# A change to a kernel

A Trainium2 kernel in raw Bass. Each change is traced through the code before it is run; then its result is given, and at the end why.

## The inputs

From the reference program:

~~~python
D_MODEL = 2048
BATCH = 1
SEQ = 512
DEPTH = 1
D_MIX = D_MODEL
W_POOL = D_MIX // 4
W_CONV = D_MIX // 4
W_DSA = D_MIX // 4
W_NSA = D_MIX - W_POOL - W_CONV - W_DSA
HEAD_DIM = 128
POOL_WINDOWS = (2, 4, 8, 16)
N_POOL_GROUPS = len(POOL_WINDOWS)
POOL_GROUP = W_POOL // N_POOL_GROUPS
CONV_WIDTH = 31
DSA_HEADS = W_DSA // HEAD_DIM
IDX_HEADS = 8
IDX_DIM = 64
DSA_TOPK_MAX = 256
NSA_HEADS = W_NSA // HEAD_DIM
NSA_CMP_BLOCK = 32
NSA_CMP_STRIDE = 16
NSA_SEL_BLOCK = 64
NSA_SEL_TOPK = 16
NSA_WINDOW = 512
Q_BLOCK = 128
D_FF = ((8 * D_MODEL + 3 * 256 - 1) // (3 * 256)) * 256
DN_ALPHA = (2 * DEPTH) ** 0.25
DN_BETA = (8 * DEPTH) ** -0.25
ATTN_SCALE = HEAD_DIM ** -0.5
IDX_SCALE = (IDX_HEADS * IDX_DIM) ** -0.5
IN_SIZES = (
    W_POOL,
    W_CONV, W_CONV,
    W_DSA, HEAD_DIM, HEAD_DIM,
    IDX_HEADS * IDX_DIM, IDX_DIM, IDX_HEADS,
    W_NSA,
    HEAD_DIM, HEAD_DIM,
    HEAD_DIM, HEAD_DIM,
    HEAD_DIM, HEAD_DIM,
    NSA_HEADS * 3,
)
def setup_inputs(seed: int = 0) -> dict:
    key = jax.random.key(seed)
    ks = jax.random.split(key, 24)
    L = DEPTH
    def nrm(k, shape, scale):
        return jax.random.normal(k, shape, jnp.float32) * scale
    return {
        'x': nrm(ks[0], (BATCH, SEQ, D_MODEL), 1.0),
        'w_in': nrm(ks[1], (L, D_MODEL, D_IN), D_MODEL ** -0.5),
        'w_out': nrm(ks[2], (L, D_MIX, D_MODEL), D_MIX ** -0.5 * DN_BETA),
        'pool_w': nrm(ks[3], (L, N_POOL_GROUPS, POOL_GROUP, POOL_GROUP), POOL_GROUP ** -0.5),
        'pool_scale': 1.0 + nrm(ks[4], (L, W_POOL), 0.1),
        'conv_w': nrm(ks[5], (L, CONV_WIDTH, W_CONV), CONV_WIDTH ** -0.5),
        'conv_b': nrm(ks[6], (L, W_CONV), 0.02),
        'conv_ln_g': 1.0 + nrm(ks[7], (L, W_CONV), 0.05),
        'conv_ln_b': nrm(ks[8], (L, W_CONV), 0.02),
        'conv_pw_w': nrm(ks[9], (L, W_CONV, W_CONV), W_CONV ** -0.5),
        'conv_pw_b': nrm(ks[10], (L, W_CONV), 0.02),
        'cmp_pos_k': nrm(ks[11], (L, NSA_CMP_BLOCK, HEAD_DIM), 0.1),
        'cmp_pos_v': nrm(ks[12], (L, NSA_CMP_BLOCK, HEAD_DIM), 0.1),
        'cmp_k_w1': nrm(ks[13], (L, NSA_CMP_BLOCK * HEAD_DIM, HEAD_DIM), (NSA_CMP_BLOCK * HEAD_DIM) ** -0.5),
        'cmp_k_w2': nrm(ks[14], (L, HEAD_DIM, HEAD_DIM), HEAD_DIM ** -0.5),
        'cmp_v_w1': nrm(ks[15], (L, NSA_CMP_BLOCK * HEAD_DIM, HEAD_DIM), (NSA_CMP_BLOCK * HEAD_DIM) ** -0.5),
        'cmp_v_w2': nrm(ks[16], (L, HEAD_DIM, HEAD_DIM), HEAD_DIM ** -0.5),
        'ln1_g': 1.0 + nrm(ks[17], (L, D_MODEL), 0.05),
        'ln1_b': nrm(ks[18], (L, D_MODEL), 0.02),
        'ln2_g': 1.0 + nrm(ks[19], (L, D_MODEL), 0.05),
        'ln2_b': nrm(ks[20], (L, D_MODEL), 0.02),
        'w_gate_up': nrm(ks[21], (L, D_MODEL, 2 * D_FF), D_MODEL ** -0.5),
        'w_down': nrm(ks[22], (L, D_FF, D_MODEL), D_FF ** -0.5 * DN_BETA),
    }
def setup_inputs(seed=0):
    import zlib
    import numpy as np
    out = dict(_drawn_inputs(seed))
    spreads = {}
    factors = {'conv_b': 8.0,
     'conv_ln_g': 6.256,
     'conv_ln_b': 24.303,
     'conv_pw_b': 8.0,
     'cmp_pos_k': 8.0,
     'cmp_pos_v': 7.445,
     'cmp_k_w1': 4.116,
     'cmp_k_w2': 4.119,
     'ln1_b': 2.731,
     'ln2_b': 2.875,
     'pool_scale': 3.813}
    for name, (base, spread) in spreads.items():
        noise = np.random.default_rng([zlib.crc32(name.encode()), seed]).standard_normal(out[name].shape)
        drawn = base * np.exp(spread * noise) if base else spread * noise
        out[name] = jnp.asarray(drawn.astype(out[name].dtype))
    for name, factor in factors.items():
        out[name] = (out[name] * factor).astype(out[name].dtype)
    return out
~~~

## The kernel

This version passes the check below. Parts that the changes do not touch are left out, as marked.

~~~python
from collections import namedtuple
from contextlib import ExitStack
import numpy as np
import concourse.bass as bass
from concourse import mybir
F32 = mybir.dt.float32
F32R = mybir.dt.float32r
ALU = mybir.AluOpType
ACT = mybir.ActivationFunctionType
AX = mybir.AxisListType
P = 128
SEQ = 512
D_MODEL = 2048
KT = D_MODEL // P
TT = SEQ // P
D_FF = 5632
HEADS = 4
IDX_HEADS, IDX_DIM = 8, 64
TOPK = min(256, SEQ // 4)
CONV_WIDTH = 31
CMP_BLOCK, CMP_STRIDE = 32, 16
N_CMP = (SEQ - CMP_BLOCK) // CMP_STRIDE + 1
N_COL = N_CMP + 1
COL_TILES = P // N_COL
ALPHA = 2.0 ** 0.25
LN_EPS = 1e-5
ATTN_SCALE = float(P) ** -0.5
IDX_SCALE = float(IDX_HEADS * IDX_DIM) ** -0.5
SLOPES_DSA = [2.0 ** -(2 * h + 1) for h in range(HEADS)]
SLOPES_NSA = [2.0 ** -(2 * h + 2) for h in range(HEADS)]
MASKED = -1e30
PICKED = -3e38
SLAB = 2048
C_POOL, C_A, C_G, C_DQ, C_IQ, C_IK, C_NQ, C_NG = 0, 512, 1024, 1536, 2304, 2816, 2888, 4168
W_IKW, W_NG = IDX_DIM + IDX_HEADS, 3 * HEADS
W_PARTS = ((0, 0, 4), (1, 0, 4), (0, 4, 8), (1, 4, 8), (0, 8, KT), (1, 8, KT))
X_PARTS = ((0, 2), (2, 4), (4, 8), (8, 12), (12, KT))
FIRST_LOADS = (("w", 0), ("x", 0), ("w", 1), ("x", 1), ("w", 2), ("w", 3), ("x", 2), ("w", 4), ("w", 5), ("x", 3), ("x", 4))
N_IDX, N_IKWG, N_CONV, N_POOL, N_QKV = 0, 4, 5, 13, 17
N_IN = 33
N_OUT = 16
FF_CHUNKS = D_FF // P
FF_GROUPS = FF_CHUNKS // 4
S_IQ, S_IKWG, S_CONV, S_SPARE, S_POOL, S_DQ, S_DK, S_DV, S_NQ = 0, 4, 5, 9, 10, 14, 18, 19, 20
S_CK, S_CV, S_SK, S_SV, S_WK, S_WV = 24, 25, 26, 27, 28, 29
N_SLOTS = 30
CONV_OUT = [S_SPARE, S_CONV, S_CONV + 1, S_CONV + 2]
CONV_BANKS = [2, 3, 4, 5]
VEC_ROWS = CONV_WIDTH + 5
V_CB, V_LG, V_LB, V_PB, V_PS = range(CONV_WIDTH, VEC_ROWS)
UNITS = [(S_DQ + h, S_DK, S_DV, SLOPES_DSA[h]) for h in range(HEADS)]
for _h in range(HEADS):
    UNITS += [(S_NQ + _h, S_SK, S_SV, SLOPES_NSA[_h]), (S_NQ + _h, S_WK, S_WV, SLOPES_NSA[_h])]
N_UNITS = len(UNITS)
N_TILES = N_UNITS * TT
SLAB_OF = {S_POOL + g: N_POOL + g for g in range(4)}
SLAB_OF.update({S_DQ + s: N_QKV + s for s in range(16)})
T_SLOTS = [S_IQ, S_IQ + 1, S_IQ + 2, S_IQ + 3, S_IKWG, S_CONV + 3, S_CONV, S_CONV + 1]
RING = len(T_SLOTS)
EARLY = 6
TURN_LAG = EARLY
WEIGH_LAG = TURN_LAG + 2
OUT_LAG = WEIGH_LAG + 1
LO_LAG = OUT_LAG + 1
X1_BANKS = [0, 1, 2, 3, 4, 5, 0, 1, 2, 3, 6, 7, 0, 1, 2, 3]
PE_BLOCKS = 2
SEL_OFF = [None, 0, 2 * P, 5 * P]
MIX_ORDER = [0, 1, 4, 5, 6, 7, 2, 3] + list(range(8, 16))
# ... lines 69 to 74 stand in the diff
PIECES = 7
LOWS = 12
Unit = namedtuple("Unit", "u q par m k")
def ff_units():
    kinds = []
    for g in range(FF_GROUPS - 1):
        kinds += [(4 * g, None), (4 * g + 1, None), (4 * g + 2, None), (None, 2 * g), (None, 2 * g + 1), (4 * g + 3, None)]
    kinds += [(FF_CHUNKS - 4, None), (FF_CHUNKS - 3, None)]
    return [Unit(u, PIECES * u, u % 2, m, k) for u, (m, k) in enumerate(kinds)]
FF_UNITS = ff_units()
TAIL_Q = PIECES * len(FF_UNITS)
N_DOWN = 2 * (FF_GROUPS - 1)
def low_count(m, part):
    last = m // 4 == FF_GROUPS - 1
    first = {"a12": 5, "a22": 6, "s21": 7, "s4": 8}[part]
    return LOWS * (m // 4) + first + (m % 4) * (2 if last else 4)
def head_of(u):
    return u if u < HEADS else HEADS + (u - HEADS) // 2
def closes_head(u):
    return u < HEADS or (u - HEADS) % 2 == 1
def build(nc, x, x_t, w_in, w_out, pool_w, pool_scale, conv_w, conv_b, conv_ln_g, conv_ln_b, conv_pw_w,
          conv_pw_b, cmp_pos_k, cmp_pos_v, cmp_k_w1, cmp_k_w2, cmp_v_w1, cmp_v_w2, ln1_g, ln1_b,
          ln2_g, ln2_b, w_gate_up, w_down, out):
    with ExitStack() as ctx:
        def sb(name, shape, dt=F32, where=ctx):
            return where.enter_context(nc.sbuf_tensor(name, shape, dt))
        def sem(name):
            return ctx.enter_context(nc.semaphore(name))
        psum = ctx.enter_context(nc.psum_tensor("psum", [P, 8, SEQ], F32))
        eps = sb("eps", [P, 1])
        std = sb("std", [P, TT])
        w_room = sb("w_room", [P, 4 * SLAB + P + SHIFT], F32R)
        w_hi, w_lo = (w_room[:, SHIFT + at:SHIFT + at + 2 * SLAB].rearrange("p (s n) -> p s n", s=2)
                      for at in (0, 2 * SLAB + P))
        act = sb("act", [P, 2, KT, SEQ], F32R)
        act_hi, act_lo = act[:, 0, :, :], act[:, 1, :, :]
        raw = sb("raw", [P, 2, SLAB])
        between = sb("between", [P, P - SHIFT])
        mixing = ExitStack()
        with mixing:
            def sbm(name, shape):
                return sb(name, shape, F32, mixing)
            proj = sbm("proj", [P, N_SLOTS, SEQ])
            dist = sbm("dist", [P, SEQ])
            sel = sbm("sel", [P, 9 * P])
            pt = sbm("pt", [P, 2, 13 * P])
            blk = sbm("blk", [P, 2, CMP_BLOCK * CMP_BLOCK])
            cmp_p = sbm("cmp_p", [P, 16 * N_COL])
            vecs = sbm("vecs", [P, 4, VEC_ROWS])
            pos = sbm("pos", [P, 2 * CMP_BLOCK])
            iwg = sbm("iwg", [P, TT, W_IKW + W_NG])
            cmp_dist = sbm("cmp_dist", [P, TT * N_COL])
            cmp_kT = sbm("cmp_kT", [P, N_COL])
            cmp_h = sbm("cmp_h", [P, 2, N_COL])
            cmp_v = sbm("cmp_v", [P, P])
            ident_sum = sbm("ident_sum", [P, N_COL])
            w2 = sbm("w2", [P, 2, P])
            inv_count = sbm("inv_count", [P, 16])
            top8 = sbm("top8", [P, 8])
            row_max = sbm("row_max", [P, RING])
            neg_max = sbm("neg_max", [P, RING])
            row_sum = sbm("row_sum", [P, RING])
            row_inv = sbm("row_inv", [P, RING])
            cmp_m = sbm("cmp_m", [P, 16])
            cmp_r = sbm("cmp_r", [P, 16])
            v1_room = sbm("v1_room", [P, SLAB])
            ident = sbm("ident", [P, P])
        feed = ExitStack()
        feed_ctx = ctx.enter_context(feed)
        acc_scope = ExitStack()
        with acc_scope:
            acc = sb("acc", [P, TT, D_MODEL], F32, acc_scope)
        nat = sb("nat", [P, 2, SEQ], F32, feed)
        hs4 = sb("hs4", [P, 2, 2, HALF_TOKS], F32R, feed)
        hs21 = sb("hs21", [P, 2, 2, SEQ], F32R, feed)
        stage = sb("stage", [P, 4, 2, SEQ], F32, feed)
        raw_c = sb("raw_c", [P, 2, GRAN], F32, feed)
        temps = sb("temps", [P, 4, HALF_TOKS], F32, feed)
        a12_scope = ExitStack()
        with a12_scope:
            a12 = sb("a12", [P, KT // 2, HALF_TOKS], F32, a12_scope)
        h01 = sb("h01", [P, 2, 2, SEQ], F32R, feed)
        a11_scope = ExitStack()
        with a11_scope:
            a11 = sb("a11", [P, KT // 2, HALF_TOKS], F32, a11_scope)
        h23 = sb("h23", [P, 2, 2, SEQ], F32R, feed)
        a2_scope = ExitStack()
        with a2_scope:
            below_s1 = sb("below_s1", [P, SHIFT], F32, a2_scope)
            s1 = sb("s1", [P, KT // 2, HALF_TOKS], F32, a2_scope)
            below_a2 = sb("below_a2", [P, SLAB], F32, a2_scope)
            a21 = sb("a21", [P, KT // 2, HALF_TOKS], F32, a2_scope)
            a22 = sb("a22", [P, KT // 2, HALF_TOKS], F32, a2_scope)
        x_room = sb("x_room", [P, 4 * SLAB + SHIFT], F32R, feed)
        xs_1, xs_2 = (x_room[:, SHIFT + at:SHIFT + at + 2 * SLAB].rearrange("p (a k n) -> p a k n", a=2, n=HALF_TOKS)
                      for at in (0, 2 * SLAB))
        first_norm = ExitStack()
        with first_norm:
            ln1_gain = sb("ln1_gain", [P, D_MODEL], F32, first_norm)
            ln1_bias = sb("ln1_bias", [P, D_MODEL], F32, first_norm)
        s4_scope = ExitStack()
        with s4_scope:
            xs_4 = sb("xs_4", [P, 2, KT // 2, HALF_TOKS], F32R, s4_scope)
        ln2_gain = sb("ln2_gain", [P, D_MODEL], F32, feed)
        ln2_bias = sb("ln2_bias", [P, D_MODEL], F32, feed)
        tail_sums = sb("tail_sums", [P, TT - 1, 4], F32, feed)
        minus_mean = sb("minus_mean", [P, TT - 1], F32, feed)
        square_sum = sb("square_sum", [P, TT - 1], F32, feed)
        gains, biases = (ln1_gain, ln2_gain), (ln1_bias, ln2_bias)
        x_raw = proj[:, 0:KT, :]
        vec_nat = sel[0:VEC_ROWS, 0:SEQ]
        pos_nat = sel[0:2 * CMP_BLOCK, SEQ:SEQ + P]
        later = cmp_p[:, 0:P]
        ones = cmp_p[:, P:2 * P]
        ik_high = blk[64:128, 0, 0:SEQ]
        relu_ring = pt[:, :, :].rearrange("p a b -> p (a b)")[:, 0:6 * SEQ].rearrange("p (r s) -> p r s", r=6)
        squares = relu_ring
        rstd_conv = proj[:, S_CONV + 3, :]
        tmp_a, tmp_b = blk[:, 0, 0:SEQ], blk[:, 0, SEQ:2 * SEQ]
        cmp_pre = proj[:, S_IKWG, 0:2 * P]
        cmp_pT = blk[:, 0, 0:SEQ]
        spare_1, spare_2 = ((x_room[:, at:at + SLAB], x_room[:, at + SLAB:at + 2 * SLAB])
                            for at in (SHIFT, SHIFT + 2 * SLAB))
        spare_4 = tuple(xs_4[:, a, :, :].rearrange("p k n -> p (k n)") for a in range(2))
        late = [(x_room[:, at:at + GRAN], x_room[:, at + GRAN:at + 2 * GRAN]) for at in range(0, 8 * GRAN, 2 * GRAN)]
        raw_slot = [raw[:, i // 2, (i % 2) * GRAN:(i % 2 + 1) * GRAN] for i in range(4)] + \
            [raw_c[:, i, :] for i in range(2)]
        def ring_hi(at):
            r = at % 4
            return w_room[:, r * GRAN:r * GRAN + GRAN]
        def ring_lo(at):
            r = at % 4
            return w_room[:, P + (4 + r) * GRAN:P + (4 + r) * GRAN + GRAN]
        def block_pair(room):
            flat = room[:, :, :, :].rearrange("p a j n -> p (a j n)")
            return tuple(flat[:, at:at + GRAN].rearrange("p (a j n) -> p a j n", a=2, j=2) for at in (0, GRAN))
        h11, hs3 = block_pair(h01)
        h12, h22 = block_pair(h23)
        x11, x12, x21, x22 = (stage[:, at, :, :] for at in range(4))
        hs2, hs1 = hs21[:, :, :, 0:HALF_TOKS], hs21[:, :, :, HALF_TOKS:SEQ]
        def h_tile(k, part, i):
# ... lines 216 to 221 stand in the diff
                     "s3": act_lo[:, 0:kh, HALF_TOKS:SEQ]}
        s_source = {"s1": s1, "s2": a22, "s4": a12, "s3": a11}
        s_temp, p5_temp, p16_temp, p167_temp = (temps[:, i, :] for i in range(4))
        g2_room = [psum[:, bank, HALF_TOKS:SEQ] for bank in (1, 6)]
        rstd_diagonal, ones_row = temps[:, 1, 0:P], temps[0:1, 1, P:2 * P]
        feed_ident, small = temps[:, 0, 0:P], temps[:, 0, P:2 * P]
        stats = small[:, 0:TT * 24].rearrange("p (i n s) -> p i n s", i=TT, n=4)
        moments = small[:, TT * 24:TT * 26].rearrange("p (i s) -> p i s", i=TT)
        rstd, shift = small[:, TT * 26:TT * 27], small[:, TT * 27:TT * 28]
        silu_g = temps[:, 2:4, :].rearrange("p a n -> p (a n)")
        r1 = [psum[:, 4 + i, 0:HALF_TOKS] for i in range(2)]
        r2, r3 = psum[:, 6, 0:HALF_TOKS], psum[:, 7, 0:HALF_TOKS]
        d1, d2, d3 = psum[:, 2:4, :], psum[:, 0:2, :], psum[:, 5:8:2, :]
        pt_flat = pt[:, :, :].rearrange("p a b -> p (a b)")
        aux_weights = {"v0": proj[:, S_IQ:S_IQ + 4, :].rearrange("p k s -> p (k s)"), "v1": v1_room[:, :],
                       "pool": pt_flat[:, 0:SEQ], "pw": pt_flat[:, SEQ:SEQ + SLAB]}
        raw_loaded = [sem(f"raw_loaded{i}") for i in range(2)]
        aux_loaded = {name: sem(f"aux_loaded_{name}") for name in aux_weights}
        aux_used = sem("aux_used")
        split_begun = sem("split_begun")
        hi_done = sem("hi_done")
        split_done = sem("split_done")
        slab_done = sem("slab_done")
        x_loaded = [sem(f"x_loaded{i}") for i in range(len(X_PARTS))]
        small_loaded = sem("small_loaded")
        const_ready = sem("const_ready")
        ident_ready = sem("ident_ready")
        xt_hi = sem("xt_hi")
        xt_lo = sem("xt_lo")
        bank_free = [sem(f"bank_free{i}") for i in range(2)]
        vec_t = sem("vec_t")
        vec_ready = sem("vec_ready")
        iwg_t = sem("iwg_t")
        iwg_ready = sem("iwg_ready")
        gates_ready = sem("gates_ready")
        ik_dup = sem("ik_dup")
        logit_done = sem("logit_done")
        relu_done = sem("relu_done")
        relu_used = sem("relu_used")
        dve = sem("dve")
        conv_out = sem("conv_out")
        channel_sum = sem("channel_sum")
        mean_done = sem("mean_done")
        centred = sem("centred")
        squared = sem("squared")
        var_done = sem("var_done")
        std_ready = sem("std_ready")
        normed = sem("normed")
        silu_ready = sem("silu_ready")
        pw_done = sem("pw_done")
        pool_in = sem("pool_in")
        pool_done = sem("pool_done")
        v_t = sem("v_t")
        v_nat = sem("v_nat")
        blk_ready = sem("blk_ready")
        cmp_pre_ready = sem("cmp_pre_ready")
        cmp_pre_t = sem("cmp_pre_t")
        gelu_ready = sem("gelu_ready")
        cmp2_done = sem("cmp2_done")
        cmp_kv = sem("cmp_kv")
        cmp_logit = sem("cmp_logit")
        cmp_shift = sem("cmp_shift")
        cmp_exp = sem("cmp_exp")
        cmp_prob = sem("cmp_prob")
        cmp_t = sem("cmp_t")
        cmp_t_ready = sem("cmp_t_ready")
        qk_done = sem("qk_done")
        scored = sem("scored")
        max_ready = sem("max_ready")
        exp_done = sem("exp_done")
        inv_ready = sem("inv_ready")
        prob_ready = sem("prob_ready")
        tr_done = sem("tr_done")
        pt_ready = sem("pt_ready")
        pv_done = sem("pv_done")
        mix_hi = sem("mix_hi")
        mix_split = sem("mix_split")
        part_loaded = [sem(f"part_loaded{i}") for i in range(len(W_PARTS))]
        part_hi = sem("part_hi")
        part_lo = sem("part_lo")
# ... lines 302 to 320 left out
        s_natural = sem("s_natural")
        s_high = sem("s_high")
# ... lines 323 to 325 left out
        lo_ready = sem("lo_ready")
# ... lines 327 to 382 left out
        def _(sp):
# ... lines 384 to 406 left out
            for n in (2, 3):
                sp.wait_ge(part_lo, n + 3)
                load(n % 2, win[:, :, C_IQ + n * P:C_IQ + (n + 1) * P], KT)
            sp.wait_ge(split_done, N_IKWG - 1)
            ikwg = raw[:, 0, 0:KT * (W_IKW + W_NG)].rearrange("p (k n) -> p k n", k=KT)
            nc.sync.dma_start(ikwg[:, :, 0:W_IKW], win[:, :, C_IK:C_IK + W_IKW]).then_inc(raw_loaded[0], 16)
            nc.sync.dma_start(ikwg[:, :, W_IKW:], win[:, :, C_NG:C_NG + W_NG]).then_inc(raw_loaded[0], 16)
            with sp.Fori(0, 4) as c:
                sp.wait_ge(split_done, 2 * c + (N_CONV - 1))
                load(1, win[:, :, bass.ds(c * P + C_G, P)], KT)
                sp.wait_ge(split_done, 2 * c + N_CONV)
                load(0, win[:, :, bass.ds(c * P + C_A, P)], KT)
            def pairs(count, first, column):
                with sp.Fori(0, count) as c:
                    sp.wait_ge(split_done, 2 * c + (first - 1))
                    load(1, win[:, :, bass.ds(c * (2 * P) + column, P)], KT)
                    sp.wait_ge(split_done, 2 * c + first)
                    load(0, win[:, :, bass.ds(c * (2 * P) + (column + P), P)], KT)
# ... lines 425 to 454 left out
            def gate_up(first, chunk):
                for u in range(2):
                    sp.wait_ge(split_done, first + (u - 1))
                    load((u + 1) % 2, wgu[:, :, bass.ds(chunk * P + u * D_FF, P)], KT)
# ... lines 459 to 474 left out
            def load_b11(un):
                load_block(un, 2 + un.par, 0, 0)
            def load_b12(un):
                load_block(un, un.par, 0, 1)
# ... lines 479 to 482 left out
            def released(un, e):
                sp.wait_ge(lo_ready, un.q + e + 1)
# ... lines 485 to 519 left out
            sp.wait_ge(lo_ready, TAIL_Q + 1)
            load_down(0, last, 6)
            sp.wait_ge(lo_ready, TAIL_Q + 2)
# ... lines 523 to 538 left out
        def _(pool):
# ... lines 540 to 585 left out
            split(0, 48, N_IKWG, KT * (W_IKW + W_NG))
# ... lines 587 to 665 left out
        def _(pe):
# ... lines 667 to 671 left out
            for _ in range(24):
                nc.tensor.transpose(psum[:, 7, 0:P], ident[:, :], ident[:, :])
            def feature_slab(bank, slot, ready, m=P):
                pe.wait_ge(split_done, ready)
                for k in range(KT):
                    cols = slice(k * m, (k + 1) * m)
                    mm = passes(psum[0:m, bank, :], w_hi[:, slot, cols], w_lo[:, slot, cols],
                                act_hi[:, k, :], act_lo[:, k, :], k == 0, k == KT - 1)
# ... lines 680 to 691 left out
            def part_slab(n, ks, done):
                pe.wait_ge(part_lo, done)
                for k in ks:
# ... lines 695 to 697 left out
                    mm = passes(psum[:, n % 2, :], w_hi[:, n % 2, cols], w_lo[:, n % 2, cols],
                                act_hi[:, k, :], act_lo[:, k, :], k == 0, k == KT - 1)
                if ks[-1] == KT - 1:
# ... lines 701 to 706 left out
            part_slab(2, range(kh, KT), 8)
# ... lines 708 to 786 left out
            def scores(g):
                q, k, _, _ = UNITS[g // TT]
# ... lines 789 to 860 left out
            def out_tile(n, part, i, slab, last=None):
                toks, out_ap = slice(i * P, (i + 1) * P), psum[:, 4 * (n % 2) + i, :]
                w_h, w_l = slab
                for k in range(4):
                    t, cols = 4 * part + k, slice(k * SEQ, (k + 1) * SEQ)
                    first_mm, last_mm = t == 0, (part == 3 if last is None else last) and k == 3
                    nc.tensor.matmul(out_ap, act_hi[:, t, toks], w_h[:, cols], start=first_mm, stop=False)
                    nc.tensor.matmul(out_ap, act_lo[:, t, toks], w_h[:, cols], start=False, stop=False)
                    mm = nc.tensor.matmul(out_ap, act_hi[:, t, toks], w_l[:, cols], start=False, stop=last_mm)
# ... lines 870 to 902 left out
                        if i == TT - 1:
                            mm.then_inc(slab_done, 1)
                        elif part == 3:
                            mm.then_inc(tile_done, 1)
            pe.wait_ge(split_done, FF0 - 3)
            for i in range(TT):
                pe.wait_ge(tile_added, TILES0 + 4 + i + 1)
                mm = out_tile(3, 0, i, ring(FF0 - 4))
            mm.then_inc(slab_done, 1)
            def turn_x1(i):
                pe.wait_ge(x1_ready[i], 1)
                pe.wait_ge(ident_ready, 2)
                for q in range(4):
                    e = 4 * i + q
                    if e in (10, 11):
                        pe.wait_ge(tile_added, TILES0 + 12 + (e - 8) + 1)
                    elif e >= 6:
                        pe.wait_ge(x1_lo, e - 5)
                    elif e >= 4:
                        pe.wait_ge(tile_added, TILES0 + 12 + (e - 4) + 1)
                    for k in range(4):
                        mm = nc.tensor.transpose(psum[:, X1_BANKS[e], k * P:(k + 1) * P],
                                                 acc[:, i, (4 * q + k) * P:(4 * q + k + 1) * P], feed_ident)
                    mm.then_inc(x1_t, 1)
            for i in range(TT):
                if i >= 2:
                    turn_x1(i - 2)
                parts = [(1, spare_2), (2, spare_1), (3, ring(FF0 - 3))]
                if i == TT - 1:
                    parts = parts[2:] + parts[:2]
                for e, (part, slab) in enumerate(parts):
                    if i == 0:
                        pe.wait_ge(split_done, FF0 - 3 + part)
                    mm = out_tile(3, part, i, slab, last=e == 2)
                    if i == TT - 1:
                        mm.then_inc(slab_done, 1)
                    elif e == 2:
                        mm.then_inc(tile_done, 1)
            for half in range(2):
                pe.wait_ge(x1_lo, 8 * half + 8)
                toks = slice(half * half_toks, (half + 1) * half_toks)
                for v in range(2):
                    u = v if half == 0 else 1 - v
                    pe.wait_ge(split_done, FF0 + 1 + u)
                    for k in range(KT):
                        cols = slice(k * P, (k + 1) * P)
                        mm = passes(psum[:, 4 + u, toks], w_hi[:, 1 - u, cols], w_lo[:, 1 - u, cols],
                                    act_hi[:, k, toks], act_lo[:, k, toks], k == 0, k == KT - 1)
                        if half == 0 and (v, k) in ((0, 1), (1, KT // 2 - 1)):
                            turn_x1(2 + v)
                    if half == 1:
                        mm.then_inc(slab_done, 1)
            pe.wait_ge(x1_kept, 4 * TT)
            for u in range(2):
                pe.wait_ge(split_done, FF0 + 3 + u)
                slab_hi, slab_lo = spare_4 if u == 0 else (w_hi[:, 1, :], w_lo[:, 1, :])
                for k in range(KT):
                    cols = slice(k * P, (k + 1) * P)
                    mm = passes(psum[:, 6 + u, :], slab_hi[:, cols], slab_lo[:, cols],
                                act_hi[:, k, :], act_lo[:, k, :], k == 0, k == KT - 1)
                mm.then_inc(slab_done, 1)
            pe.wait_ge(hid_ready, 1)
            for b in range(2):
                nc.tensor.matmul(psum[:, b, :], act_hi[:, KT // 2, 0:P], act_hi[:, KT // 2, :], start=True, stop=True)
            early, after = slice(0, HALF_TOKS), slice(HALF_TOKS, SEQ)
            def product(un, e, out_ap, mov_hi, mov_lo, opens):
                pe.wait_ge(lo_ready, un.q + e + 1)
                stat_hi, stat_lo = ring_hi(un.q + e), ring_lo(un.q + e)
                for k in range(kh):
                    cols = slice(k * P, (k + 1) * P)
                    nc.tensor.matmul(out_ap, stat_hi[:, cols], mov_hi[:, k, :], start=opens and k == 0, stop=False,
                                     skip_group_check=not opens)
                    nc.tensor.matmul(out_ap, stat_hi[:, cols], mov_lo[:, k, :], start=False, stop=False,
                                     skip_group_check=not opens)
                    mm = nc.tensor.matmul(out_ap, stat_lo[:, cols], mov_hi[:, k, :], start=False, stop=k == kh - 1,
                                          skip_group_check=not opens)
                mm.then_inc(gran_done, 1)
            def chunk(un):
                m, par, first = un.m, un.par, un.m == 0
                if m >= 2:
# ... lines 983 to 988 stand in the diff
                    pe.wait_ge(s_low, 2)
                product(un, 1, r3, s_hi["s1"], s_lo_part["s1"], True)
                pe.wait_ge(p1_seeded, m + 1)
                if first:
                    pe.wait_ge(s_low, 4)
                product(un, 2, r2, s_hi["s2"], s_lo_part["s2"], False)
                pe.wait_ge(p5_copied, m + 1)
                if first:
                    pe.wait_ge(s_low, 6)
                product(un, 3, r3, s_hi["s4"], s_lo_part["s4"], False)
                pe.wait_ge(p16_copied, m + 1)
                if first:
                    pe.wait_ge(s_low, 8)
                product(un, 4, r2, s_hi["s3"], s_lo_part["s3"], False)
                product(un, 5, r1[par], act_hi[:, kh:KT, early], act_lo[:, kh:KT, early], False)
                pe.wait_ge(p167_copied, m + 1)
                product(un, 6, r2, act_hi[:, kh:KT, after], act_lo[:, kh:KT, after], False)
            def down_product(un, e, out_ap, room, opens):
                pe.wait_ge(lo_ready, un.q + e + 1)
                w_h, w_l = ring_hi(un.q + e), ring_lo(un.q + e)
                for i in range(2):
                    toks = slice(i * P, (i + 1) * P)
                    for j in range(2):
                        cols = slice(j * SEQ, (j + 1) * SEQ)
                        nc.tensor.matmul(out_ap[:, i, :], room[:, 0, j, toks], w_h[:, cols], start=opens and j == 0,
                                         stop=False, skip_group_check=not opens)
                        nc.tensor.matmul(out_ap[:, i, :], room[:, 1, j, toks], w_h[:, cols], start=False, stop=False,
                                         skip_group_check=not opens)
                        mm = nc.tensor.matmul(out_ap[:, i, :], room[:, 0, j, toks], w_l[:, cols], start=False,
                                              stop=j == 1, skip_group_check=not opens)
                mm.then_inc(gran_done, 1)
            def down(un):
                k, g = un.k, un.k // 2
                if k % 2 == 0:
                    pe.wait_ge(hid_lo, LOWS * (g + 1))
                if k > 0:
                    pe.wait_ge(x11_copied, k)
                down_product(un, 0, d1, h11, True)
                if k % 2 == 0:
                    pe.wait_ge(c12_done, 4 * g + 4)
                    pe.wait_ge(c11_done, 4 * g + 2)
                else:
                    pe.wait_ge(x12_added, k)
                down_product(un, 1, d3, hs1, True)
                pe.wait_ge(down_seeded, k + 1)
                down_product(un, 2, d2, hs2, False)
                pe.wait_ge(x22_copied, k + 1)
                down_product(un, 3, d3, hs4, False)
                pe.wait_ge(x12_copied, k + 1)
                down_product(un, 4, d2, hs3, False)
                down_product(un, 5, d1, h12, False)
                pe.wait_ge(x22_added, k + 1)
                down_product(un, 6, d2, h22, False)
            def down_products(i, k, stat, w_h, w_l, col):
                cols, out_ap = slice(col * SEQ, (col + 1) * SEQ), psum[:, stat, :]
                nc.tensor.matmul(out_ap, h_tile(k, 0, i), w_h[:, cols], start=k == 0, stop=False)
                nc.tensor.matmul(out_ap, h_tile(k, 1, i), w_h[:, cols], start=False, stop=False)
                return nc.tensor.matmul(out_ap, h_tile(k, 0, i), w_l[:, cols], start=False, stop=k == 3)
            for un in FF_UNITS:
                if un.k is None:
                    chunk(un)
                else:
                    down(un)
            added = TILES0 + 16
            hid_last = LOWS * (FF_GROUPS - 1) + 8
            for e in range(16):
                i, n = e // 4, e % 4
                if e < 2:
                    pe.wait_ge(x21_copied, N_DOWN)
                elif e < 4:
                    pe.wait_ge(x11_copied, N_DOWN)
                elif e >= 8:
                    pe.wait_ge(tile_added, added + e - 8 + 1)
                elif e == 4:
                    pe.wait_ge(c11_done, FF_CHUNKS - 2)
                    pe.wait_ge(g2_ready, FF_CHUNKS - 2)
                    pe.wait_ge(c12_done, FF_CHUNKS - 1)
                    pe.wait_ge(h2_ready, FF_CHUNKS - 2)
                for k in range(4):
                    piece = 2 * n + k // 2
# ... lines 1069 to 1072 left out
                    if i == 0 and piece < 4:
                        pe.wait_ge(lo_ready, TAIL_Q + piece + 1)
                    elif i == 0:
                        pe.wait_ge(late_low, piece - 3)
                    w_h, w_l = late[piece - 4] if piece >= 4 else (ring_hi(TAIL_Q + piece), ring_lo(TAIL_Q + piece))
# ... lines 1078 to 1085 left out
            for _ in range(24):
# ... lines 1087 to 1093 left out
        def _(act):
# ... lines 1095 to 1097 left out
            for kind, j in FIRST_LOADS:
# ... lines 1099 to 1101 left out
                else:
                    act.wait_ge(x_loaded[j], 16)
                    for k in range(*X_PARTS[j]):
                        nc.scalar.copy(act_hi[:, k, :], x_raw[:, k, :]).then_inc(xt_hi, 1)
# ... lines 1106 to 1108 left out
            part_high(2, kh, KT)
# ... lines 1110 to 1169 left out
            def mix_high(m):
                chunk, product = MIX_ORDER[m], psum[:, MIX_BANKS[m], :]
                if chunk < 4:
                    act.wait_ge(pool_done, chunk + 1)
                    nc.scalar.activation(act_hi[:, chunk, :], product, ACT.Copy,
                                         scale=vecs[:, chunk, V_PS:V_PS + 1]).then_inc(mix_hi, 1)
                else:
                    act.wait_ge(pw_done, chunk - 3)
                    nc.scalar.activation(act_hi[:, chunk, :], product, ACT.Identity,
# ... lines 1179 to 1214 left out
            def head_out(u):
                if closes_head(u):
                    o = head_of(u)
                    act.wait_ge(pv_done, u + 1)
                    nc.scalar.copy(act_hi[:, MIX_ORDER[8 + o], :], psum[:, 6 + o % 2, :]).then_inc(mix_hi, 1)
# ... lines 1220 to 1230 left out
            def x1_high(i):
                for q in range(4):
                    e = 4 * i + q
                    act.wait_ge(x1_t, e + 1)
                    nc.scalar.copy(act_hi[:, 4 * q:4 * q + 4, i * P:(i + 1) * P],
# ... lines 1236 to 1267 left out
            def high(at, src):
                nc.scalar.copy(ring_hi(at), src).then_inc(hi_ready, 1)
            def unit_high(un, e):
                if e == 0:
                    act.wait_ge(block_loaded[2 + un.par], 16 * (un.u // 2 + 1))
# ... lines 1273 to 1282 left out
                high(un.q + e, raw_slot[(2 + un.par, 2 + un.par, 2 + un.par, 4, un.par, 5, 2 + un.par)[e]])
# ... lines 1284 to 1300 left out
            def chunk(un):
                m, par, g = un.m, un.par, un.m // 4
# ... lines 1303 to 1309 left out
                nc.scalar.copy(r2, r1[par]).then_inc(p1_seeded, 1)
# ... lines 1311 to 1314 left out
                elif m > 0:
                    act.wait_ge(h2_ready, m)
                    part_high(h11, prev, nat[:, prev, 0:HALF_TOKS])
# ... lines 1318 to 1328 left out
                elif kind == 3 and g == FF_GROUPS - 2 or kind == 0 and last:
                    part_high(hs3, prev, nat[:, prev, HALF_TOKS:SEQ])
# ... lines 1331 to 1349 left out
                nc.scalar.activation(p5_temp, r1[par], ACT.Silu).then_inc(c11_done, 1)
# ... lines 1351 to 1406 left out
            part_high(h11, 0, nat[:, 0, 0:HALF_TOKS])
# ... lines 1408 to 1414 left out
            part_high(h11, 1, nat[:, 1, 0:HALF_TOKS])
# ... lines 1416 to 1426 left out
            for i in range(TT - 1):
                for n in range(4):
                    act.wait_ge(tile_added, added + 4 * i + n + 1)
                    nc.scalar.activation(act_hi[:, n, :], acc[:, i, n * SEQ:(n + 1) * SEQ], ACT.Copy,
# ... lines 1431 to 1435 left out
                nc.scalar.activation(act_hi[:, 0:4, :].rearrange("p k s -> p (k s)"), acc[:, i, :], ACT.Square,
# ... lines 1437 to 1448 left out
        def _(ve):
# ... lines 1450 to 1459 left out
            for kind, j in FIRST_LOADS:
                if kind == "w":
                    part_low(*W_PARTS[j], j + 1)
                else:
                    for k in range(*X_PARTS[j]):
                        ve.wait_ge(xt_hi, k + 1)
                        nc.vector.tensor_tensor(act_lo[:, k, :], x_raw[:, k, :], act_hi[:, k, :].bitcast(F32),
                                                ALU.subtract).then_inc(xt_lo, 1)
            part_low(2, 0, kh, 7)
            part_low(2, kh, KT, 8)
# ... lines 1470 to 1493 left out
            for i in range(1, TT):
# ... lines 1495 to 1511 left out
                for _ in range(TOPK // 8):
# ... lines 1513 to 1588 left out
            def mix_lo(m, bank, **affine):
                lo, hi = act_lo[:, MIX_ORDER[m], :], act_hi[:, MIX_ORDER[m], :].bitcast(F32)
# ... lines 1591 to 1714 left out
            def x1_split(i):
                for q in range(4):
# ... lines 1717 to 1722 left out
                    nc.vector.tensor_tensor(act_lo[here],
                                            psum[:, X1_BANKS[e], :].rearrange("p (k s) -> p k s", k=4),
                                            act_hi[here].bitcast(F32), ALU.subtract).then_inc(x1_lo, 1)
# ... lines 1726 to 1751 left out
            def low(q, hi, lo, src):
                ve.wait_ge(hi_ready, q + 1)
                nc.vector.tensor_tensor(lo, src, hi.bitcast(F32), ALU.subtract).then_inc(lo_ready, 1)
            def unit_low(un, e):
                b11, b12, b22, b21 = raw_slot[2 + un.par], raw_slot[un.par], raw_slot[4], raw_slot[5]
                low(un.q + e, ring_hi(un.q + e), ring_lo(un.q + e), (b11, b11, b11, b22, b12, b21, b11)[e])
                if e == 0:
                    ve.wait_ge(block_loaded[un.par], 16 * (un.u // 2 + 1))
# ... lines 1760 to 1767 left out
            def tail_low(d):
                hi, lo = ring_hi(TAIL_Q + d), ring_lo(TAIL_Q + d)
                ve.wait_ge(hi_ready, TAIL_Q + 2 * d + 1)
                nc.vector.tensor_tensor(lo, raw_slot[TAIL_SLOTS[d][0]], hi.bitcast(F32), ALU.subtract)\
                    .then_inc(lo_ready, 1)
# ... lines 1773 to 1780 left out
            def third_sum(j):
                nc.vector.tensor_tensor(s_temp, nat[:, j, 0:HALF_TOKS], nat[:, j, HALF_TOKS:SEQ], ALU.subtract)\
# ... lines 1783 to 1788 left out
            def chunk(un):
# ... lines 1790 to 1797 left out
                nat_e, nat_a = nat[:, prev, 0:HALF_TOKS], nat[:, prev, HALF_TOKS:SEQ]
# ... lines 1799 to 1829 left out
                h1 = p16_temp if kind < 2 else nat[:, j, 0:HALF_TOKS]
                nc.vector.tensor_tensor(h1, p16_temp, p5_temp, ALU.mult).then_inc(h1_ready, 1)
                following(un, 2)
                if kind < 2:
                    ve.wait_ge(h1_ready, m + 1)
                    if not last:
                        link(nc.vector.tensor_tensor(s_temp, p16_temp, nat[:, j, 0:HALF_TOKS], ALU.add))
# ... lines 1837 to 1840 left out
                h2 = p167_temp if kind < 2 else nat[:, j, HALF_TOKS:SEQ]
# ... lines 1842 to 1871 left out
            part_low(h11, 0, nat[:, 0, 0:HALF_TOKS], 1)
# ... lines 1873 to 1885 left out
            part_low(h11, 1, nat[:, 1, 0:HALF_TOKS], 3)
# ... lines 1887 to 1935 left out
def kernel(**inputs):
# ... lines 1937 to 1940 left out
    by_feature = inputs["x"][0].T.reshape(KT, P, SEQ).transpose(1, 0, 2)
# ... lines 1942 to 1950 left out
~~~

## The check

Each version is built for the chip and then run in the instruction-level simulator with its race detector on. The run must end, and the outputs must be finite and agree with the reference within bounds. A version can fail by a data race, a semaphore race, a deadlock, NaN or inf, wrong values, a read of memory that it has not written, or a refusal by the build. The simulator fills memory that was never written with NaN and refuses most reads of bytes that still belong to an earlier tile.

## Change 1, to the kernel above

~~~diff
--- before.py
+++ after.py
@@ -69,6 +69,7 @@
 MIX_BANKS = [4, 5, 6, 7, 4, 5, 6, 7]
 GRAN = SLAB // 2
 SHIFT = 16
+TURN_IN = 4
 HALF_TOKS = SEQ // 2
 S_ORDER = ("s1", "s2", "s4", "s3")
 TAIL_SLOTS = ((0, 32), (2, 32), (4, 63), (5, 63), (1, 32), (3, 32), (0, 33), (2, 33))
@@ -216,6 +217,7 @@
             room = ((h11, h12), (hs3, h22))[i // 2][k // 2]
             return room[:, part, k % 2, (i % 2) * P:(i % 2 + 1) * P]
         kh = KT // 2
+        near_act = act_hi[:, KT // 2:KT // 2 + 2, :].rearrange("p k s -> p (k s)")[:, SEQ - SHIFT // 2:SEQ - SHIFT // 2 + HALF_TOKS]
         s_hi = {"s1": xs_1[:, 1, :, :], "s2": xs_2[:, 0, :, :], "s4": xs_4[:, 0, :, :],
                 "s3": act_hi[:, 0:kh, HALF_TOKS:SEQ]}
         s_lo_part = {"s1": xs_1[:, 0, :, :], "s2": xs_2[:, 1, :, :], "s4": xs_4[:, 1, :, :],
@@ -983,6 +985,10 @@
                     pe.wait_ge(c11_done, m - 1)
                 if m % 4 == 3:
                     pe.wait_ge(x12_added, 2 * (m // 4) + 2)
+                if m % 4 == 0:
+                    pe.wait_ge(lo_ready, un.q + 1)
+                    for _ in range(TURN_IN):
+                        nc.tensor.matmul(r1[par], ring_hi(un.q)[:, 0:P], near_act, start=True, stop=True)
                 product(un, 0, r1[par], act_hi[:, 0:kh, early], act_lo[:, 0:kh, early], True)
                 pe.wait_ge(c12_done, m + 1)
                 if first:
~~~

### Trace

1. Hunk by hunk.
   - The first adds the constant `TURN_IN = 4`.
   - The second adds the view `near_act`: two k rows (8 and 9) of `act_hi`, flattened, columns 504 to 759.
   - The third adds, in the PE `chunk(un)` for `m % 4 == 0`, a wait on `lo_ready` and four matmuls. They read `ring_hi(un.q)[:, 0:P]` and `near_act` and write `r1[par]`, with no increment.

2. Shapes and legality. `act_hi[:, 8:10, :]` is [128, 2, 512] with row step 512, so "p k s -> p (k s)" gives 1024 contiguous columns. `SEQ - SHIFT // 2` = 504 and 504 + 256 = 760, which is inside 1024. That covers row 8 tokens 504..511 and row 9 tokens 0..247. The stationary operand is [128, 128] and the output `psum[:, 4 + par, 0:HALF_TOKS]` is [128, 256], which is 1 KiB of one 2 KiB bank. Both operands are F32R from SBUF, as in `product`. The start, 504 * 4 = 2016 bytes into its row, is a multiple of the element size. Legal.

3. Are all bytes of `near_act` written, and by x1 data? `x1_high` writes rows `4 * q:4 * q + 4` for each token block i. Rows 8 and 9 belong to q = 2, with i = 3 for row 8's tail and i = 0, 1 for row 9. The PE waited `x1_lo` at 8 and then 16 before the two gate halves, and each `x1_lo` increment follows a subtraction that reads the high part. All 16 were therefore complete before any feed unit, and the warm matmul on `act_hi[:, KT // 2, :]` already reads row 8 there.

4. Does anything rewrite rows 8 or 9 during the feed? The s3 views occupy `act_hi[:, 0:kh, HALF_TOKS:SEQ]`, rows 0..7 only. Products 5 and 6 of every chunk read `act_hi[:, kh:KT, early]` and `after`, so those rows must stay constant to m = 41. The printed tail writes touch rows 0..3. All added reads precede the same unit's products 5 and 6 on the PE queue, so a later writer ordered after those is ordered after these too.

5. Which r1 bank, and is it free? `kinds` has six units per group, so m = 4g is u = 6g, par 0, bank 4. For m = 4 (u = 6) the line `pe.wait_ge(c11_done, m - 1)` asks 3, covering chunks 0, 1 and 2. Chunk 2 (u = 2, par 0) was bank 4's last user, and its Silu read raises `c11_done`. For m = 20 the wait is 19 and covers chunk 18 (u = 26, par 0). For m = 40 (u = 60) the wait is 39 and covers chunk 38 (u = 56, par 0). The `nc.scalar.copy(r2, r1[par])` of those chunks is earlier on ScalarE's FIFO than that Silu.

6. And m = 0? No `c11_done` wait exists. Bank 4 then held the first gate slab. Product 0 opens with `pe.wait_ge(lo_ready, un.q + e + 1)` at value 1 and starts bank 4; the added code takes the identical wait at 1 before its first write. Nothing stands between them, so the first write to bank 4 has the same predecessors as product 0's. The ACT and VE lines that order those readers are partly left out, but the added writes need no more than product 0.

7. Could the down products collide? `d1` is banks 2, 3, `d2` is 0, 1 and `d3` is 5 and 7. Bank 4 is in none, and `g2_room` is banks 1 and 6. The `m % 4 == 3` wait guards bank 5 and does not concern par 0.

8. Does `start=True` spoil an accumulation? By the Trainium skill's page on PSUM, a first matmul clears written bits over the whole bank in the quadrants touched. The junk groups clear bank 4 and close with `stop=True`; then product 0, k == 0, with `opens` True starts again and overwrites all 256 columns. No other accumulation lives in bank 4 at that point, and nobody reads the junk: the first reader copies `r1[par]` after product 0's increment.

9. Ring slot: un.q = 0, 42, ..., 420, slots 0, 2, .... `lo_ready` at un.q + 1 implies both halves are written, since `low` waits for `hi_ready`. Reuse of the slot follows `gran_done`, raised by product 0's last matmul. The TensorE page says matmuls start and complete in program order, so the four added reads finish before it.

10. Deadlock or semaphore race? The new wait repeats the value product 0 takes next, with only matmuls added between, and no increment is added. Counts of `gran_done` stay the same. The cost is 11 * 4 = 44 matmuls and no space.

11. Weighing: the riskiest access is the early write of bank 4. It closes by `c11_done` at m - 1 for m = 4 to 40, and by product 0's own `lo_ready` wait at m = 0. The junk is overwritten by product 0's `start`. The forecast is a pass.

Verdict before the run: it passes the check (chance of passing: 96 in 100).

### Result

The version passed the check.

## Why change 1 passed

A near version failed with a data race:

~~~text
RaceCondition: Single-core race (core 0)
WRITE(act) without proper synchronization with prior op READ(act) which is PE instruction #3112, but this WRITE is only synchronized with PE instructions through #3106.
Prior Instruction I-4198 :  PE Matmult out=[dt.float32@psum_set+2048:[[4096, 128], [1, 256]]] in=[dt.float32r@act_set+504:[[16384, 128], [1, 256]], dt.float32r@w_room_set:[[8336, 128], [1, 128]]] start_tensor_calc=True stop_tensor_calc=True tile_size=(128, 128) tile_position=(0, 0) 
Current Instruction I-14628 : ACT TensorCopy wait:S[s_natural]>=8 out=[dt.float32r@act_set+256:[[16384, 128], [512, 4], [1, 256]]] in=[dt.float32@a11_set:[[2048, 128], [1, 1024]]]  update:S[s_high]++1
~~~

From that version to this one:

~~~diff
--- before.py
+++ after.py
@@ -218,5 +218,5 @@
             return room[:, part, k % 2, (i % 2) * P:(i % 2 + 1) * P]
         kh = KT // 2
-        near_act = act_hi[:, 0:2, :].rearrange("p k s -> p (k s)")[:, SEQ - SHIFT // 2:SEQ - SHIFT // 2 + HALF_TOKS]
+        near_act = act_hi[:, KT // 2:KT // 2 + 2, :].rearrange("p k s -> p (k s)")[:, SEQ - SHIFT // 2:SEQ - SHIFT // 2 + HALF_TOKS]
         s_hi = {"s1": xs_1[:, 1, :, :], "s2": xs_2[:, 0, :, :], "s4": xs_4[:, 0, :, :],
                 "s3": act_hi[:, 0:kh, HALF_TOKS:SEQ]}
~~~

The easiest place to break is the moving operand of the four added matmuls. `near_act` flattens rows 8 and 9 of `act_hi` and takes columns 504 to 759: tokens 504..511 of row 8 and tokens 0..247 of row 9. The s3 views occupy `act_hi[:, 0:kh, HALF_TOKS:SEQ]`, rows 0 to 7, so their writes miss these bytes.

The near version used `act_hi[:, 0:2, :]`. Its message shows the read at `act_set+504` with 256 columns, and a ScalarE TensorCopy into `act_set+256`, four rows of 256 columns with step 512. The write's first row spans 256..511, the read 504..759, so eight columns, 504..511, overlap. The copy waits for `s_natural` at 8 and was synchronized with PE only through #3106, while the read is #3112. Product 0 reads only `early`, so it never needed ordering against that copy.

The rule comes from the message: a write must be ordered after the earlier read of the same bytes. Here disjoint rows remove the need.

The bytes are complete by the `x1_lo` waits at 8 and 16. Bank 4 is protected by `c11_done` at `m - 1` from m = 4 on. At m = 0 the added write stands directly before product 0's, with the same wait, and product 0 restarts the bank.

On a chip. No chip run of this version is shown, and a pass in the simulator leaves that open.

The trace in hindsight. The forecast was right. Step 4 decided it, by setting the s3 rows 0..7 against rows 8 and 9; steps 3, 5 and 6 closed the data and the bank. Recounted: columns 504 to 759, chunk 18 at u = 26, chunk 38 at u = 56, un.q up to 420, and 11 * 4 = 44 matmuls all hold. Step 8's first reader and step 9's slot reuse rest partly on left-out waits, as do step 6's earlier readers, which the step admits. The pass settles these in the simulator only.

To carry over. When extra matmuls read a shifted window of a live buffer, work out the rows and columns it crosses and compare them with every later rewrite of that buffer; neighbouring products that read only one half of the tokens never needed ordering against a rewrite of the other half, so it may be missing.
